# Earlier projection of the decode queries, so that the cached-key dot products start during the second group of prompt tiles

A Trainium2 kernel in Tile, reviewed for correctness before it was run.

## The reference

~~~python
import math, functools
import jax, jax.numpy as jnp
from jax import lax
import numpy as np
D_MODEL = 1024
BATCH = 1
SEQ = 2048
DEPTH = 1
DEC_BATCH = 8
DEC_SEQ = 8
PAST_LEN = 4096
PAGE_SIZE = 128
D_MIX = D_MODEL
HD_A = 64
H_A = (D_MIX // 2) // HD_A
D_A = H_A * HD_A
H_B = 4
DV_B = (D_MIX - D_A) // H_B
DK_B = DV_B // 2
D_B = H_B * DV_B
GATE_RANK = 16
GATE_TAU = 16.0
GLA_CHUNK = 64
DILATED = ((128, 1), (512, 4), (2048, 16))
MAX_WINDOW = 2048
BAND_BLOCK = 128
ROPE_THETA = 10000.0
EPS = 1e-6
SPLIT_SIZES = (D_A, D_A, D_A, H_B * DK_B, H_B * DK_B, D_B, GATE_RANK, D_A, D_B)
D_IN = sum(SPLIT_SIZES)
kernel_name = 'hymba_dilated_swa_gla_step'
def split_points():
    return [int(i) for i in np.cumsum(SPLIT_SIZES)[:-1]]
def rmsnorm(x, g):
    xf = x.astype(jnp.float32)
    y = xf * lax.rsqrt(jnp.mean(xf * xf, axis=-1, keepdims=True) + EPS)
    return (y * g.astype(jnp.float32)).astype(x.dtype)
def rope(x, pos):
    half = x.shape[-1] // 2
    inv_freq = ROPE_THETA ** (-jnp.arange(half, dtype=jnp.float32) / half)
    ang = pos.astype(jnp.float32)[:, None] * inv_freq[None, :]
    cos = jnp.cos(ang)[None, :, None, :]
    sin = jnp.sin(ang)[None, :, None, :]
    xf = x.astype(jnp.float32)
    x1, x2 = xf[..., :half], xf[..., half:]
    return jnp.concatenate([x1 * cos - x2 * sin, x2 * cos + x1 * sin], axis=-1).astype(x.dtype)
def softmax_attend(s, v, out_spec):
    m = jnp.max(s, axis=-1, keepdims=True)
    p = jnp.exp(s - m)
    den = jnp.sum(p, axis=-1)
    o = jnp.einsum(out_spec, p, v) / den[..., None]
    return o, m[..., 0] + jnp.log(den)
def dilated_branch_prompt(q, k, v, window, dil):
    B, S, H, hd = q.shape
    n_keys = window // dil + 1
    lm = S // dil
    nb = -(-lm // BAND_BLOCK)
    lp = nb * BAND_BLOCK
    def by_residue(a):
        a = a.reshape(B, lm, dil, H, hd).transpose(0, 2, 1, 3, 4)
        a = jnp.pad(a, ((0, 0), (0, 0), (0, lp - lm), (0, 0), (0, 0)))
        return a.reshape(B, dil, nb, BAND_BLOCK, H, hd)
    def with_prev(a):
        prev = jnp.concatenate([jnp.zeros_like(a[:, :, :1]), a[:, :, :-1]], axis=2)
        return jnp.concatenate([prev, a], axis=3)
    qr = by_residue(q)
    kk = with_prev(by_residue(k))
    vv = with_prev(by_residue(v))
    qi = jnp.arange(BAND_BLOCK)[:, None] + BAND_BLOCK
    ki = jnp.arange(2 * BAND_BLOCK)[None, :]
    dist = qi - ki
    key_m = (jnp.arange(nb)[:, None, None] - 1) * BAND_BLOCK + ki[None]
    valid = (dist >= 0) & (dist < n_keys) & (key_m >= 0)
    s = jnp.einsum('brnqhd,brnkhd->brnqhk', qr, kk) * (hd ** -0.5)
    s = jnp.where(valid[None, None, :, :, None, :], s, -jnp.inf)
    o, lse = softmax_attend(s, vv, 'brnqhk,brnkhd->brnqhd')
    o = o.reshape(B, dil, lp, H, hd)[:, :, :lm].transpose(0, 2, 1, 3, 4).reshape(B, S, H, hd)
    lse = lse.reshape(B, dil, lp, H)[:, :, :lm].transpose(0, 2, 1, 3).reshape(B, S, H)
    return o, lse
def dilated_branch_sample(q, k_buf, v_buf, window, dil):
    T = q.shape[1]
    W = k_buf.shape[1] - T
    hd = q.shape[-1]
    n_keys = window // dil + 1
    idx = W + jnp.arange(T)[:, None] - dil * jnp.arange(n_keys)[None, :]
    valid = idx >= 0
    idx = jnp.maximum(idx, 0)
    kg = k_buf[:, idx]
    vg = v_buf[:, idx]
    s = jnp.einsum('bthd,btnhd->bthn', q, kg) * (hd ** -0.5)
    s = jnp.where(valid[None, :, None, :], s, -jnp.inf)
    return softmax_attend(s, vg, 'bthn,btnhd->bthd')
def dilated_mixture(results):
    outs = jnp.stack([r[0] for r in results], axis=0)
    lses = jnp.stack([r[1] for r in results], axis=0)
    alpha = jax.nn.softmax(lses, axis=0)
    return jnp.einsum('gblh,gblhd->blhd', alpha, outs)
def attend_prompt(q, k, v):
    qf, kf, vf = (a.astype(jnp.float32) for a in (q, k, v))
    return dilated_mixture([dilated_branch_prompt(qf, kf, vf, w, d) for w, d in DILATED])
def attend_sample(k_past, v_past, q, k, v):
    qf = q.astype(jnp.float32)
    k_buf = jnp.concatenate([k_past.astype(jnp.float32), k.astype(jnp.float32)], axis=1)
    v_buf = jnp.concatenate([v_past.astype(jnp.float32), v.astype(jnp.float32)], axis=1)
    return dilated_mixture([dilated_branch_sample(qf, k_buf, v_buf, w, d) for w, d in DILATED])
def gla_chunked(q, k, v, log_a, s0):
    B, L, H, dk = q.shape
    dv = v.shape[-1]
    c = math.gcd(L, GLA_CHUNK)
    n = L // c
    def to_chunks(a):
        return a.astype(jnp.float32).reshape(B, n, c, H, a.shape[-1]).transpose(1, 0, 3, 2, 4)
    causal = jnp.tril(jnp.ones((c, c), dtype=bool))
    def step(state, xs):
        qc, kc, vc, gc = xs
        b = jnp.cumsum(gc, axis=2)
        diff = b[:, :, :, None, :] - b[:, :, None, :, :]
        decay = jnp.exp(jnp.where(causal[:, :, None], diff, -jnp.inf))
        scores = jnp.einsum('bhtk,bhsk,bhtsk->bhts', qc, kc, decay)
        o = (jnp.einsum('bhts,bhsv->bhtv', scores, vc)
             + jnp.einsum('bhtk,bhkv->bhtv', qc * jnp.exp(b), state))
        b_last = b[:, :, -1]
        state = (jnp.exp(b_last)[..., None] * state
                 + jnp.einsum('bhsk,bhsv->bhkv', kc * jnp.exp(b_last[:, :, None] - b), vc))
        return state, o
    s_fin, o = lax.scan(step, s0.astype(jnp.float32),
                        (to_chunks(q), to_chunks(k), to_chunks(v), to_chunks(log_a)))
    return o.transpose(1, 0, 3, 2, 4).reshape(B, L, H, dv), s_fin
def mixer_layer(x, pos, attend, s0, norm_w, w_in, w_gate_up, b_gate, q_norm_w, k_norm_w,
                gla_norm_w, w_out):
    B, L, _ = x.shape
    h = rmsnorm(x, norm_w)
    z = h @ w_in
    q, k, v, qb, kb, vb, g_lr, gate_a, gate_b = jnp.split(z, split_points(), axis=-1)
    heads = lambda a, nh: a.reshape(B, L, nh, -1)
    q = rope(rmsnorm(heads(q, H_A), q_norm_w), pos)
    k = rope(rmsnorm(heads(k, H_A), k_norm_w), pos)
    v = heads(v, H_A)
    o_a = attend(q, k, v)
    log_a = jax.nn.log_sigmoid((g_lr @ w_gate_up + b_gate).astype(jnp.float32)) / GATE_TAU
    o_b, s_fin = gla_chunked(heads(qb, H_B) * (DK_B ** -0.5), heads(kb, H_B), heads(vb, H_B),
                             heads(log_a, H_B), s0)
    o_b = rmsnorm(o_b, gla_norm_w)
    mixed = jnp.concatenate(
        [o_a.reshape(B, L, D_A) * jax.nn.silu(gate_a.astype(jnp.float32)),
         o_b.reshape(B, L, D_B) * jax.nn.silu(gate_b.astype(jnp.float32))], axis=-1)
    y = x + mixed.astype(x.dtype) @ w_out
    return y, k, v, s_fin
def setup_inputs(seed: int = 0) -> dict:
    key = jax.random.key(seed)
    ks = jax.random.split(key, 13)
    win = min(MAX_WINDOW, PAST_LEN)
    nrm = lambda kk, shape, scale: scale * jax.random.normal(kk, shape, dtype=jnp.float32)
    return {
        'x_prompt': nrm(ks[0], (BATCH, SEQ, D_MODEL), 1.0),
        'x_sample': nrm(ks[1], (DEC_BATCH, DEC_SEQ, D_MODEL), 1.0),
        'cache_k_win': nrm(ks[2], (DEPTH, DEC_BATCH, win, H_A, HD_A), 1.0),
        'cache_v_win': nrm(ks[3], (DEPTH, DEC_BATCH, win, H_A, HD_A), 1.0),
        'state_gla': nrm(ks[4], (DEPTH, DEC_BATCH, H_B, DK_B, DV_B), 1.0),
        'norm_w': 1.0 + nrm(ks[5], (DEPTH, D_MODEL), 0.02),
        'w_in': nrm(ks[6], (DEPTH, D_MODEL, D_IN), D_MODEL ** -0.5),
        'w_gate_up': nrm(ks[7], (DEPTH, GATE_RANK, H_B * DK_B), GATE_RANK ** -0.5),
        'b_gate': nrm(ks[8], (DEPTH, H_B * DK_B), 0.1),
        'q_norm_w': 1.0 + nrm(ks[9], (DEPTH, HD_A), 0.02),
        'k_norm_w': 1.0 + nrm(ks[10], (DEPTH, HD_A), 0.02),
        'gla_norm_w': 1.0 + nrm(ks[11], (DEPTH, DV_B), 0.02),
        'w_out': nrm(ks[12], (DEPTH, D_MIX, D_MODEL), D_MIX ** -0.5),
    }
def reference(x_prompt, x_sample, cache_k_win, cache_v_win, state_gla, norm_w, w_in, w_gate_up,
              b_gate, q_norm_w, k_norm_w, gla_norm_w, w_out):
    bp, sp, _ = x_prompt.shape
    bs, ts, _ = x_sample.shape
    pos_p = jnp.arange(sp)
    pos_s = PAST_LEN + jnp.arange(ts)
    keep_p = min(MAX_WINDOW, sp)
    hp, hs = x_prompt, x_sample
    kp_l, vp_l, sp_l, ks_l, vs_l, ss_l = [], [], [], [], [], []
    for layer in range(DEPTH):
        params = (norm_w[layer], w_in[layer], w_gate_up[layer], b_gate[layer], q_norm_w[layer],
                  k_norm_w[layer], gla_norm_w[layer], w_out[layer])
        s0 = jnp.zeros((bp, H_B, DK_B, DV_B), dtype=jnp.float32)
        hp, kp, vp, st_p = mixer_layer(hp, pos_p, attend_prompt, s0, *params)
        att_s = functools.partial(attend_sample, cache_k_win[layer], cache_v_win[layer])
        hs, kn, vn, st_s = mixer_layer(hs, pos_s, att_s, state_gla[layer], *params)
        kp_l.append(kp[:, sp - keep_p:])
        vp_l.append(vp[:, sp - keep_p:])
        sp_l.append(st_p.astype(state_gla.dtype))
        ks_l.append(kn)
        vs_l.append(vn)
        ss_l.append(st_s.astype(state_gla.dtype))
    return (hp, hs, jnp.stack(kp_l), jnp.stack(vp_l), jnp.stack(sp_l),
            jnp.stack(ks_l), jnp.stack(vs_l), jnp.stack(ss_l))
_drawn_inputs = setup_inputs
def setup_inputs(seed=0):
    import zlib
    import numpy as np
    out = dict(_drawn_inputs(seed))
    spreads = {}
    factors = {'q_norm_w': 62.511, 'gla_norm_w': 18.548}
    for name, (base, spread) in spreads.items():
        noise = np.random.default_rng([zlib.crc32(name.encode()), seed]).standard_normal(out[name].shape)
        drawn = base * np.exp(spread * noise) if base else spread * noise
        out[name] = __import__('jax').numpy.asarray(drawn.astype(out[name].dtype))
    for name, factor in factors.items():
        out[name] = (out[name] * factor).astype(out[name].dtype)
    return out
~~~

## The kernel before

This version passed the check below.

Parts that the change does not touch are left out, as marked.

~~~python
from contextlib import ExitStack
import concourse.bass as bass
import concourse.tile as tile
from concourse import mybir
from concourse._compat import with_exitstack
F32 = mybir.dt.float32
F32R = mybir.dt.float32r
F16 = mybir.dt.float16
BF16 = mybir.dt.bfloat16
I32 = mybir.dt.int32
AF = mybir.ActivationFunctionType
ALU = mybir.AluOpType
AX = mybir.AxisListType
PSUM = bass.MemoryType.PSUM
DRAM = bass.MemoryType.DRAM
P = 128
D = 1024
KT = D // P
NH = 8
HD = 64
S = 2048
NT = S // P
NS = 64
EPS = 1e-6
BIG = 3.0e38
LEVELS = [1, 2, 4, 8, 16, 32, 64]
H_SCALE = 2.0**10
W_SCALE = 2.0**14
Q_SCALE = 2.0**14
K_SCALE = 2.0**11
M_SCALE = 2.0**14
P_SCALE = 2.0**10
V_SCALE = 2.0**-20
BLOCKS = {
# ... lines 35 to 43 left out
def tile_hymba(ctx: ExitStack, tc: tile.TileContext, A: dict):
    nc = tc.nc
    PE, ACT, DVE, POOL, SP = nc.tensor, nc.scalar, nc.vector, nc.gpsimd, nc.sync
    ACT.preload_act_table_set("natural_log_exp_and_others")
    dram = ctx.enter_context(tc.tile_pool(name="dram", bufs=1, space=DRAM))
    def scratch(name, rows, cols):
        return dram.tile([rows, cols], F32, name=name)
    RT = S + NS
# ... lines 52 to 65 left out
    h_d = dram.tile([NT * P, 2 * KT * P], F16, name="h_d")
    kp_d = dram.tile([S, 2 * NH * HD], F16, name="kp_d")
    qp_d = dram.tile([S, 2 * NH * HD], F16, name="qp_d")
    vp_d = dram.tile([S, 2 * NH * HD], F16, name="vp_d")
# ... lines 70 to 79 left out
    cp = ctx.enter_context(tc.tile_pool(name="const", bufs=1))
    def const(name, shape, src, dt=F32, eng=None):
        t = cp.tile(shape, dt, name=name)
        (eng or SP).dma_start(t[:], src)
        return t
    ident = const("ident", [P, P], A["c_ident"])
    nw = const("nw", [P, KT], A["norm_w"][0].rearrange("(k p) -> p k", p=P))
    ident64 = cp.tile([P, 64], F32, name="ident64")
# ... lines 88 to 91 left out
    ones = cp.tile([P, 1], F32, name="ones")
    DVE.memset(ones[:], 1.0)
    ln_h = cp.tile([P, 1], F32, name="ln_h")
    DVE.memset(ln_h[:], 10 * 0.6931471805599453)
    def rsqrt(pool, out, ss, scale, n, w, tag, factor=1.0, eng=None):
        v = pool.tile([P, w], F32, name=f"rv_{tag}", tag=f"rv{w}")
        r = pool.tile([P, w], F32, name=f"rr_{tag}", tag=f"rr{w}")
        a = pool.tile([P, w], F32, name=f"ra_{tag}", tag=f"ra{w}")
        (eng or DVE).tensor_scalar(v[:n], ss, scale, EPS, ALU.mult, ALU.add)
        ACT.activation(r[:n], v[:n], AF.Ln)
        bias = {} if factor == 1.0 else {"bias": ln_h[:n]}
# ... lines 103 to 118 left out
    class gla_core:
        def __init__(self, pools, st, row0, n, C, levels, scan_m, mask, tagp, full=None, keep=None):
            self.keep = keep or (pools[1], 2)
            self.pools, self.st, self.row0, self.n, self.C = pools, st, row0, n, C
            self.levels, self.scan_m, self.mask, self.tagp = levels, scan_m, mask, tagp
            self.full, self.nch = full, n // C
        def load(self):
            gl = self.pools[0]
            row0, n, C, nch, tagp = self.row0, self.n, self.C, self.nch, self.tagp
            zqk = self.zqk = gl.tile([P, nch, 512], F32, name=f"zqk_{tagp}", tag="zqk")
            SP.dma_start(zqk[:C], zqk_d[row0 : row0 + n, :].rearrange("(c p) f -> p c f", p=C))
        def load_gates(self):
            gl = self.pools[0]
            row0, n, C, nch, tagp = self.row0, self.n, self.C, self.nch, self.tagp
            zg = self.zg = gl.tile([P, nch, 16], F32, name=f"zg_{tagp}", tag="zg")
            SP.dma_start(zg[:C], zg_d[row0 : row0 + n, :].rearrange("(c p) f -> p c f", p=C))
        def turn(self):
            gl, gt, ps_t, ps_s, ps_p = self.pools
            n, C, nch, tagp, zqk, zg = self.n, self.C, self.nch, self.tagp, self.zqk, self.zg
            prod = gt.tile([P, nch, 256], F32, name=f"prod_{tagp}", tag="gt", bufs=2)
            POOL.tensor_tensor(prod[:C], zqk[:C, :, 0:256], zqk[:C, :, 256:512], ALU.mult)
            dd = gt.tile([P, nch * 4], F32, name=f"dd_{tagp}", tag="dd")
# ... lines 141 to 144 left out
            Ac = self.Ac = keep.tile(
# ... lines 146 to 153 left out
            kq = keep.tile([P, 2, 2, n], F32, name=f"kq_{tagp}", tag="kqg", bufs=two)
            kT, qT = self.kT, self.qT = kq[:, 0], kq[:, 1]
            gT = keep.tile([17, n], F32, name=f"gT_{tagp}", tag="gT", bufs=two)
            POOL.memset(gT[:], 1.0)
            pg = ps_p.tile([P, 512], F32, name=f"pg_{tagp}", tag="PT")
# ... lines 159 to 161 left out
            for c in range(nch):
                pt = ps_p.tile([P, 512], F32, name=f"ptg_{tagp}_{c}", tag="PT")
# ... lines 164 to 173 left out
        def decay(self):
            gl, gt, ps_t, ps_s, ps_p = self.pools
            n, tagp, gT = self.n, self.tagp, self.gT
            u = ps_p.tile([P, 512], F32, name=f"u_{tagp}", tag="PT")
# ... lines 178 to 182 left out
            la = gt.tile([P, 2, n], F32, name=f"la_{tagp}", tag="gt", bufs=2)
# ... lines 184 to 189 left out
            b = self.b = keep.tile([P, 2, n], F32, name=f"b_{tagp}", tag="bg", bufs=two)
# ... lines 191 to 194 left out
            eb = self.eb = keep.tile([P, 2, n], F32, name=f"eb_{tagp}", tag="eb", bufs=two)
            ACT.activation(eb[:], b[:], AF.Exp, scale=1.0 / 16.0)
        def front(self, li):
            gt, st, n, B = self.pools[1], self.st, self.n, self.levels[li]
            halves = lambda f: f.rearrange("p (m two B) -> p m two B", two=2, B=B)
            M = n // B
            bv = halves(self.b[:].rearrange("p a c -> p (a c)"))
            D = gt.tile([P, 2 * n], F32, name=f"D_{self.tagp}_{B}", tag="D", bufs=2)
# ... lines 203 to 206 left out
            E = st["E"][li % 2]
# ... lines 208 to 224 left out
        def back(self, li):
# ... lines 226 to 228 left out
            sc = ps_s.tile([P, 512], F32, name=f"sc_{self.tagp}_{B}", tag="S")
# ... lines 230 to 258 left out
        def queries(self):
            qe = self.qe = self.keep[0].tile(
# ... lines 261 to 268 left out
        def decayed(self, seg):
            gt, n, tagp = self.pools[1], self.n, self.tagp
            m = 2 * n // seg
            kd = self.kd = gt.tile([P, 2, n], F32, name=f"kd_{tagp}", tag="gt", bufs=2)
# ... lines 273 to 279 left out
        def turned(self):
            gt, ps_t, C, nch, kd = self.keep[0], self.pools[2], self.C, self.nch, self.kd
            pt = ps_t.tile([P, 512], F32, name=f"ptk_{self.tagp}", tag="O")
# ... lines 283 to 286 left out
            kdt = self.kdt = gt.tile([P, nch, 256], F32, name=f"kdt_{self.tagp}", tag="kdt", bufs=1)
            DVE.tensor_copy(kdt[:C].rearrange("p c f -> p (c f)"), pt[:C, : nch * 256])
    def gla_out(gt, O, n, row0, tagp, ss):
        ob = gt.tile([P, 512], F32, name=f"ob_{tagp}", tag="ob", bufs=2)
        ACT.activation(ob[:n], O[:n], AF.Copy)
        SP.dma_start(ob_d[row0 : row0 + n, :], ob[:n])
        for h in range(4):
            jk = gt.tile([P, P], BF16, name=f"obq_{tagp}_{h}", tag="obq", bufs=2)
# ... lines 295 to 306 left out
    def chain(*gens):
        for g in gens:
            yield from g
    WAIT = object()
    def weave(*parts, until=()):
        until = list(until or parts)
        parts = list(parts)
        for p in parts:
# ... lines 315 to 325 left out
    W = S
    with ExitStack() as c1:
        ps_Y, ps_S, ps_P, ps_O = (
            c1.enter_context(tc.tile_pool(name=f"ps_{n}", bufs=2, space=PSUM)) for n in "YSPO"
        )
        kp = c1.enter_context(tc.tile_pool(name="p1c", bufs=1))
        sm = c1.enter_context(tc.tile_pool(name="sm", bufs=2))
        wp = c1.enter_context(tc.tile_pool(name="wp", bufs=3))
        c_in, c_dot, c_first, c_att, c_b3 = (ExitStack() for _ in range(5))
        def right(stack, name, bufs):
            return stack.enter_context(
                tc.tile_pool(name=name, bufs=bufs, side="right", reuse_waits="tile")
# ... lines 338 to 344 left out
        at1 = c_att.enter_context(tc.tile_pool(name="at1", bufs=1))
        sp = c_att.enter_context(tc.tile_pool(name="sp", bufs=3))
        ptp = c_att.enter_context(tc.tile_pool(name="ptp", bufs=3))
        op = c_att.enter_context(tc.tile_pool(name="op", bufs=7))
        ap_ = c_att.enter_context(tc.tile_pool(name="ap", bufs=2))
        vp = c_att.enter_context(tc.tile_pool(name="vp", bufs=11))
        def const1(name, shape, src, dt=F32):
            t = kp.tile(shape, dt, name=name)
# ... lines 353 to 367 left out
        def attend(tag, nh, nb, scores, mask, vf, nmf, denf, OT, pre=None, post=None, neg=-1.0):
            w = nb * P
            t = {}
            def qk():
                s_ps = ps_S.tile([P, 512], F32, name=f"s_{tag}", tag="S")
                s = t["s"] = sp.tile([P, 512], F32, name=f"p_{tag}", tag="s")
                for i in range(nh):
                    prods = scores(i)
                    for n, (q, k) in enumerate(prods):
# ... lines 377 to 379 left out
                        )
                    if nh == 2 or i % 2:
                        yield
                for i in range(nh):
# ... lines 384 to 390 left out
            def tr():
                p_ps = ps_P.tile([P, 512], F32, name=f"t_{tag}", tag="PT")
# ... lines 393 to 398 left out
                pt = t["pt"] = ptp.tile([P, 2, 512], F16, name=f"pt_{tag}", tag="pt")
# ... lines 400 to 402 left out
            def pv():
                for i in range(nh):
                    o_ = OT(i)
                    for n in range(2 * nb):
# ... lines 407 to 410 left out
                        )
                    if nh == 2 or i % 2:
                        yield
                if post:
                    post()
            return [pre, qk, tr, pv]
        def added(out, O):
            o4 = O.rearrange("p (h c d) -> p h c d", c=2, d=HD)
            split_[0] += 2
            l = ptp.tile([P, 4, HD], F32, name=f"ol_{split_[0]}", tag="ol", bufs=1)
# ... lines 421 to 423 left out
        early_ht = ap_.tile([P, 4, 2, D], F16, name="early_ht", tag="kk", bufs=1)
        def fetch(t):
            n = NS if t == "s" else P
            if t in (0, 1, 2, 3):
                if t % 2 == 0:
                    early.append(ap_.tile([P, 2, D], F32, name=f"x_{t}", tag="qq"))
                x = xs[t] = early[-1][:, t % 2]
            elif t == "s":
                x = xs[t] = xp.tile([P, D], F32, name=f"x_{t}", tag="ht", bufs=1)
            else:
                x = wr.tile([P, 2, 528], F32, name=f"x_{t}", tag="wr")[:, :, :512]
# ... lines 435 to 438 left out
        def prep(t):
# ... lines 440 to 445 left out
            if t == "s":
                hs = hps.tile([P, KT, 2 * NS], F16, name="hs")
                hi, lo = hs[:, :, 0:NS], hs[:, :, NS:]
            else:
                hl = hp.tile([P, 2, KT, n], F16, name=f"hl_{u}", tag="hl")
                hi, lo = hl[:, 0], hl[:, 1]
            ss = sm.tile([P, 1], F32, name=f"ss_{u}", tag="ss")
            jk = zp.tile([P, D], BF16, name=f"jk_{u}", tag="z1")
            ACT.activation(as_x(jk[:n]), x[:n], AF.Square, accum_out=ss[:n])
            rs = sm.tile([P, 1], F32, name=f"rs_{u}", tag="rs")
            rsqrt(sm, rs[:n], ss[:n], 1.0 / D, n, 1, f"x{u}", H_SCALE)
            if t != "s":
                if t < 4:
                    ht = early_ht[:, t]
                else:
                    ht = xp.tile([P, 2, D], F16, name=f"ht_{u}", tag="ht", bufs=1)[:]
# ... lines 462 to 472 left out
            for half in range(2):
                pt = ps_P.tile([P, 512], F32, name=f"ptx_{u}_{half}", tag="PT")
# ... lines 475 to 486 left out
        def reload(t):
            hl = hp.tile([P, 2, KT, P], F16, name=f"hr_{t}", tag="hl")
# ... lines 489 to 494 left out
        def spread_max(v, tag):
            pt = ps_P.tile([P, 512], F32, name=f"mx_{tag}", tag="PT")
            PE.transpose(pt[:1, 0:P], v, ident[:])
            m = sm.tile([1, 1], F32, name=f"mm_{tag}", tag="mm")
# ... lines 499 to 504 left out
        def load_w(name, between=(), behind=()):
# ... lines 506 to 510 left out
            mx = sm.tile([P, KT], F32, name=f"wm_{name}", tag="wm")
            for k in range(KT):
                if k % 2 == 0:
                    pair = wr.tile([P, 2, 528], F32, name=f"wr_{name}_{k}", tag="wr")
# ... lines 515 to 523 left out
            for k in range(KT):
# ... lines 525 to 528 left out
                else:
                    tag = {} if name in ("q", "k", "qkb") else {"bufs": 1}
                    jk = zp.tile(
# ... lines 532 to 541 left out
            m1 = sm.tile([P, 1], F32, name=f"w1_{name}", tag="w1")
            DVE.tensor_reduce(m1[:], mx[:], AX.X, ALU.max)
            pw = kp.tile([P, 1], F32, name=f"pw_{name}")
# ... lines 545 to 551 left out
            inv = kp.tile([P, 1], F32, name=f"wi_{name}")
            DVE.tensor_scalar(inv[:], pw[:], 1.0 / (W_SCALE * sh), None, ALU.mult)
            nws = sm.tile([P, KT], F32, name=f"ns_{name}", tag="ns")
            r = sm.tile([P, 1], F32, name=f"pr_{name}", tag="pr")
# ... lines 556 to 558 left out
            w = wp.tile([P, 2, KT, 528], F16, name=f"w_{name}", tag="w")
# ... lines 560 to 571 left out
        gmax = {n_: kp.tile([P, NT + 1], F32, name=f"gmax_{n_}") for n_ in "ab"}
        heads = {}
        def qk_take(nm_, i, g, z, inv, n, t, row0):
            if i == 0:
                zs = xp.tile([P, 2, 512], F32, name=f"zs_{nm_}_{t}", tag="zs", bufs=1)
                ss = sm.tile([P, 2 * NH], F32, name=f"qs_{nm_}_{t}", tag="qs")
                cs = sm.tile([P, 2, 64], F32, name=f"cs_{nm_}_{t}", tag="cs")
# ... lines 579 to 581 left out
            sq = zp.tile([P, 512], F32, name=f"sq_{nm_}_{t}", tag="z1")
# ... lines 583 to 589 left out
        def qk_post(names, n, t):
# ... lines 591 to 593 left out
            rs = sm.tile([P, 2 * NH], F32, name=f"qr_{tag}", tag="qr")
            rsqrt(sm, rs[:n, : g * NH], ss[:n, : g * NH], 1.0 / HD, n, g * NH, tag, eng=POOL)
            i0 = "qk".index(names[0])
            ct = sm.tile([P, 2, 2, 64], F32, name=f"ct_{tag}", tag="ct", bufs=1)
            POOL.tensor_tensor(
# ... lines 599 to 601 left out
            t1 = zp.tile([P, 2, 512], F32, name=f"t1_{tag}", tag="z3", bufs=1)
            t2 = zp.tile([P, 2, 512], F32, name=f"t2_{tag}", tag="z4", bufs=1)
# ... lines 604 to 624 left out
        def post(name, z, inv, n, t):
# ... lines 626 to 628 left out
            if name == "qkb":
                o = zp.tile([P, 512], F32, name=f"zq_{t}", tag="z1")
                ACT.activation(o[:n], z, AF.Copy, scale=inv[:n])
                SP.dma_start(zqk_d[rows, :], o[:n])
            elif name == "g0":
                o = zp.tile([P, 512], F32, name=f"zg0_{t}", tag="z1")
# ... lines 635 to 637 left out
            elif name == "g1":
                o = zp.tile([P, 512], F32, name=f"zg1_{t}", tag="z1")
                ACT.activation(o[:n, :256], z, AF.Copy, scale=inv[:n])
                SP.dma_start(ga_d[rows, 256:512], o[:n, :256])
            elif name == "gb":
                o = zp.tile([P, 512], F32, name=f"zgb_{t}", tag="z2")
                ACT.activation(o[:n], z, AF.Copy, scale=inv[:n])
                SP.dma_start(gb_d[rows, :], o[:n])
            elif name == "vb":
                o = zp.tile([P, 512], F32, name=f"vbs_{t}", tag="z2")
                ACT.activation(o[:n], z, AF.Copy, scale=inv[:n])
                SP.dma_start(vb_d[rows, :], o[:n])
            elif name == "v":
                o = zp.tile([P, 512], F32, name=f"vs_{t}", tag="z2")
# ... lines 652 to 656 left out
                p_ = xp.tile([P, NH, 2, HD], F16, name=f"vp_{t}", tag="vp", bufs=1)
# ... lines 658 to 662 left out
            elif name in ("q", "k"):
                names = name if t in (0, 1, 2, 3) else "qk"
                if qk_take(name, names.index(name), len(names), z, inv, n, t, row0):
                    for nm_, o in qk_post(names, n, t).items():
                        qk_store(nm_, o, n, t, rows)
        def qk_store(nm_, o, n, t, rows):
# ... lines 669 to 675 left out
            p_ = xp.tile([P, NH, 2, HD], F16, name=f"{nm_}p_{t}", tag=f"{nm_}p", bufs=1)
# ... lines 677 to 687 left out
        def sample_sum(acc, w, hs, c0, ncol):
# ... lines 689 to 694 left out
            a = zp.tile([P, 2, 512], F32, name=f"za_{cnt[0]}", tag="z4", bufs=1)[:NS, 0]
# ... lines 696 to 707 left out
        def queries(m, pp):
            q = qs_[m, pp] = ap_.tile([P, 2, 4, 512], F16, name=f"qq_{m}_{pp}", tag="qq")
# ... lines 710 to 714 left out
        def unit(m, pp, br, x):
# ... lines 716 to 721 left out
            else:
                key, prev, dct, nb = (x, m), (x, m - 1), v2, (2 if m else 1)
                sel = sel_k = lambda ap: by4(ap, 512 * m, x)
            swap = nb == 2 and m % 2 == 0 and (br == 2 or x == 0)
            T = {}
            def pre():
# ... lines 728 to 738 left out
                vt = vp.tile(
# ... lines 740 to 747 left out
                T["o"] = op.tile([P, 4, 66], F32, name=f"o_{br}_{m}_{pp}_{x}", tag="o")
            def OT(i):
                if "O" not in T:
                    T["O"] = ps_O.tile([P, 512], F32, name=f"O_{br}_{m}_{pp}_{x}", tag="O")
# ... lines 752 to 781 left out
        def turned3(r):
            for nm_, src, nb in (("q", qp_d, 16), ("k", kp_d, 8)):
                t = b3.tile([P, nb, P], F16, name=f"T3_{nm_}_{r}", tag=f"T{nm_}")
                SP.dma_start_transpose(t[:, 0:8], by16(src, r))
                T3[r][nm_] = t
        def branch3(r):
            T = T3[r]
            def pre():
# ... lines 790 to 797 left out
                T["v"] = b3.tile([P, 1024], F16, name=f"v3_{r}", tag="v3")
                SP.dma_start(T["v"][:], by16(vp_d[:], r))
                for a in range(2):
                    T["o", a] = op.tile([P, 4, 66], F32, name=f"o3_{r}_{a}", tag="o")
            def OT(a, i):
                if ("O", a) not in T:
                    T["O", a] = ps_O.tile([P, 512], F32, name=f"O3_{r}_{a}", tag="O")
# ... lines 805 to 829 left out
        def dot(out, kt, qt, tag):
            sk = sk_state["pool"]
            pr = sk.tile([P, 512], F32, name=f"pr_{tag}", tag="pr", bufs=1)
# ... lines 833 to 840 left out
        def sample_keys(b, t):
            sk = sk_state["pool"]
            qt = sk_state["q", t] = sk.tile([P, 512], F32, name=f"qb_{b}_{t}", tag="qbc")
            SP.dma_start(qt[:], q_s[8 * b + t : 8 * b + t + 1, :].to_broadcast([P, 512]))
            k3 = sk_state["k3", t] = sk.tile([P, 512], F32, name=f"k3_{b}_{t}", tag="k3")
            SP.dma_start(k3[:], ck[b].rearrange("(m r) c -> r m c", r=16)[t])
            if t < 4:
                k2 = sk_state["k2", t] = sk.tile([P, 512], F32, name=f"k2_{b}_{t}", tag="k2")
                SP.dma_start(k2[:], ck[b, W - 512 : W, :].rearrange("(j r) c -> r j c", r=4)[t])
        def sample_scores(b, t):
            if t == 0:
                sk_state["sc"] = sk_state["pool"].tile(
# ... lines 853 to 859 left out
            if t == 7:
                keep_scores(b, sc)
        def scores_of(batches):
            todo = [(b, t) for b in batches for t in (0, 4, 1, 5, 2, 6, 3, 7)]
            def step(i):
# ... lines 865 to 869 left out
        nwa = kp.tile([P, KT], F32, name="nwa")
# ... lines 871 to 878 left out
        nwo = kp.tile([P, KT], F32, name="nwo")
# ... lines 880 to 882 left out
        m3w = at1.tile([P, 384], F32, name="m3w")
        SP.dma_start(m3w[:], A["c_m3"])
        m3c = at1.tile([P, 384], F32, name="m3c")
# ... lines 886 to 892 left out
        tabs = kp.tile([P, 2, 2, 64], F32, name="tabs")
        scl = {n_: kp.tile([P, 1], F32, name=f"scl_{n_}") for n_ in "qks"}
        for nm_, src in (("q", A["q_norm_w"]), ("k", A["k_norm_w"])):
            i = "qk".index(nm_)
            w = tabs[:, 0, i]
            SP.dma_start(w, src.to_broadcast([P, 64]))
# ... lines 899 to 916 left out
        unq = kp.tile([P, 1], F32, name="unq")
        DVE.reciprocal(unq[:], scl["q"][:])
        kk = ap_.tile([P, NH, 4, 2, P], F16, name="kk", tag="kk", bufs=1)
        from collections import deque
        work, side = deque(), deque()
        def pipeline():
            stage = [None] * 3
            def before(item):
                if item[0]:
                    f, item[0] = item[0], None
                    yield from f()
            while True:
                item = work.popleft() if work else None
                if item is None and stage == [None] * 3:
                    yield False
                    continue
                if item:
                    yield from before(item)
                    yield from item[1]()
                if work:
                    yield from before(work[0])
                if stage[2]:
                    yield from stage[2][3]()
                if stage[0]:
                    yield from stage[0][2]()
                stage = [item] + stage[:2]
        pipe = pipeline()
        def pump():
            return next(pipe) is not False
        ahead = {}
        def project(name, tiles):
            w, inv = loaded[name]
            _, ncol = BLOCKS[name]
            halves = [(name, 0, ncol)] if name != "g" else [("g0", 0, 272), ("g1", 272, 256)]
            for t in tiles:
                if (name, t) in ahead:
                    reload(ahead[name, t])
                n = NS if t == "s" else P
                for part, o0, nc_ in halves:
                    acc = ps_Y.tile([P, 512], F32, name=f"acc_{part}_{t}", tag="Y")
                    if t == "s":
                        z = sample_sum(acc, w, hT[t], o0, nc_)
                        yield
                    else:
                        hi, lo = hT[t]
                        z = acc[:, :nc_]
                        cols = slice(o0, o0 + nc_)
                        for k in range(KT):
                            for i, (a_, p_) in enumerate(((hi, 0), (hi, 1), (lo, 0))):
                                PE.matmul(
                                    z, a_[:, k, :], w[:, p_, k, cols],
                                    start=(k == 0 and i == 0), stop=(k == KT - 1 and i == 2),
                                )
                            if k < KT - 1:
                                yield
                    post(part, z, inv, n, t)
                    yield
        def steps(name):
            return (2 if name == "g" else 1) * (NT * KT + 2)
        credit = rate = 0.0
        def dot_next():
            if side:
                side.popleft()()
        def first(m):
            tiles = list(range(4 * m, 4 * m + 4))
            if m == 0:
                for name in "vqk":
                    for t in (["s"] if name == "v" else []) + tiles:
                        yield from project(name, [t])
                        if name == "v":
                            if t == 0:
                                at_once(load_w("q"))
                            elif t == 3:
                                at_once(load_w("k", (), [4, 5, 6]))
                        elif name == "k":
                            fetch(t + 7)
                            prep(t + 4)
                return
            for t in tiles:
                for name in "vqk":
                    if (name, t) == ("q", 15):
                        at_once(load_w("qkb"))
                    yield from project(name, [t])
                    dot_next()
                if t < 9:
                    fetch(t + 7)
                if t < 12:
                    prep(t + 4)
            if m == 1:
                for name in "qk":
                    yield from project(name, ["s"])
        for m in range(4):
            for _ in first(m):
                credit += 3 * rate
                while credit >= 1:
                    credit -= 1
                    pump()
            queries(m, 0)
            for pp in range(2):
                for br in (1, 2):
                    for x in range(4):
                        work.extend(unit(m, pp, br, x))
            rate = 0.62
            if m == 1:
                side.extend(scores_of(range(6)))
        c_first.close()
        order = {"qkb": [12, 13, 14, 15, *range(12)]}
        order.update((n_, list(range(NT))) for n_ in ("g", "gb"))
        uses = [(n_, t) for n_ in order for t in order[n_]]
        ahead.update((u, uses[i + 3][1]) for i, u in enumerate(uses[:-3]) if i)
        b3 = right(c_b3, "b3", 2)
        for r in range(16):
            work.extend(branch3(r))
        def attention():
            while pump():
                yield
        def rest(*names):
            for t in ["s"] + order[names[0]]:
                for name in names:
                    yield from project(name, [t])
        def dots():
            while side:
                side.popleft()()
                yield
        att = [attention(), 5.2 * len(work)]
        host = [rest("qkb"), steps("qkb")]
        weave(host, att, [chain(load_w("g"), load_w("vb")), 4 * KT], [dots(), len(side) + 3])
        c_b3.close()
        c_dot.close()
        c_att.close()
        c_gla = ExitStack()
        gst, gl, gt, gc = (
            c_gla.enter_context(tc.tile_pool(name=n_, bufs=b_, reuse_waits="tile"))
            for n_, b_ in (("gst", 1), ("gl", 2), ("gt", 1), ("gc", 1))
        )
        gpools = (gl, gt, ps_O, ps_S, ps_P)
        masks = gc.tile([P, len(LEVELS), 32], F32, name="gmask")
        scan_m = gc.tile([P, 256], F32, name="scan_m")
        wgu = gc.tile([17, 256], F32, name="wgu")
        def gla_tables():
            SP.dma_start(wgu[:16, :], A["w_gate_up"][0])
            SP.dma_start(wgu[16:17, :], A["b_gate"])
            SP.dma_start(scan_m[:], A["c_scan"])
            for r0 in (0, 64):
                SP.dma_start(
                    masks[r0 : r0 + 64], A["c_gmask"][r0 : r0 + 64, :, r0 // 2 : r0 // 2 + 32]
                )
        Sbd = []
        st = {"wgu": wgu, "E": [], "ks": [], "qbd": []}
        for lst, nm_, shape, m, eng in (
            (st["E"], "E", [P, 3, 256], 2, DVE), (st["ks"], "ks", [P, 512], 3, DVE),
            (st["qbd"], "qbd", [P, 2, 256], 3, DVE), (Sbd, "Sbd", [P, 2, 256], 2, POOL),
        ):
            for i in range(m):
                t = gst.tile(shape, F32, name=f"{nm_}{i}")
                eng.memset(t[:], 0.0)
                lst.append(t)
        full = gst.tile([P, 8, P], F32, name="full")
        POOL.memset(full[:], 0.0)
        mixed = set()
        ob_ss = kp.tile([P, 4 * (NT + 1)], F32, name="ob_ss")
        POOL.memset(ob_ss[:], 1.0)
        def at_heads(t):
            c = 0 if t == "s" else 4 * (t + 1)
            return ob_ss[:, c : c + 4]
        def chunk(core, gc):
            c, r0 = gc % 2, gc * P
            ebv = core.eb[:].rearrange("p a (c s) -> p a c s", s=P)
            vb = vbs.pop(gc)
            old, new = Sbd[gc % 2], Sbd[(gc + 1) % 2]
            U = ps_O.tile([P, 512], F32, name=f"U_{gc}", tag="O")
            for h in range(4):
                p, j = divmod(h, 2)
                PE.matmul(
                    U[64 * j : 64 * j + 64, p * P : (p + 1) * P],
                    core.kdt[:, c, 64 * h : 64 * h + 64], vb[:, h * P : (h + 1) * P],
                    start=True, stop=True,
                )
            O = ps_O.tile([P, 512], F32, name=f"O_{gc}", tag="O")
            for p in range(2):
# ... lines 1097 to 1101 left out
                for j in range(2):
                    h = 2 * p + j
                    PE.matmul(
                        O[:, h * P : (h + 1) * P], full[:, c * 4 + h, :],
                        vb[:, h * P : (h + 1) * P], start=(gc == 0), stop=(gc == 0 or j == 1),
                    )
            for p in range(2):
# ... lines 1109 to 1118 left out
        def fetch_vb(gc):
            vb = vbs[gc] = gl.tile([P, 512], F32, name=f"vb_{gc}", tag="vb")
# ... lines 1121 to 1124 left out
        def gla_prompt():
            NE, NL = S // 256, len(LEVELS)
# ... lines 1127 to 1130 left out
            cores[0].load()
            yield from upto("g0", 1)
            cores[0].load_gates()
            gla_tables()
# ... lines 1135 to 1139 left out
            for e in range(NE + 1):
# ... lines 1141 to 1143 left out
                for s in range(NL + 2):
                    if core and s < NL:
                        core.front(s)
                    if last and s == 0:
                        last.turned()
                        for c in range(2):
                            yield from upto("vb", 2 * e - 2 + c)
                            fetch_vb(2 * e - 2 + c)
                    if core and s >= 2:
# ... lines 1153 to 1160 left out
                    if s == 3 and nxt:
                        yield from upto("g0", 2 * e + 3)
                        nxt.load()
                        nxt.load_gates()
# ... lines 1165 to 1174 left out
        def sample_gla():
# ... lines 1176 to 1178 left out
            g1 = c_sg.enter_context(tc.tile_pool(name="sg1", bufs=1, reuse_waits="tile"))
            scn = g1.tile([P, NS], F32, name="scan_s")
            SP.dma_start(scn[:], A["c_scan_s"])
            bm = g1.tile([NS, 8], F32, name="bm")
            SP.dma_start(bm[:], A["c_bm"])
            yield from upto("g0", "s")
            yield from upto("vb", "s")
            vb = g1.tile([NS, 512], F32, name="vb_s")
            SP.dma_start(vb[:], vb_d[S : S + NS, :])
            own = g1.tile([P, 512], F32, name="own", tag="vx")
# ... lines 1189 to 1215 left out
            for p in range(2):
                qxs = g1.tile([P, 8, 72], F32, name=f"qxs_{p}", tag="qxs")
# ... lines 1218 to 1221 left out
                S0 = g1.tile([P, 8, 256], F32, name=f"S0_{p}", tag="S0")
# ... lines 1223 to 1230 left out
                O = ps_O.tile([P, 512], F32, name=f"O_s{p}", tag="O")
# ... lines 1232 to 1242 left out
                ob = g1.tile([NS, 256], F32, name=f"ob_s{p}", tag="ob")
                ACT.activation(ob[:], O[:NS, 0:256], AF.Copy)
                SP.dma_start(ob_d[S : S + NS, p * 256 : (p + 1) * 256], ob[:])
                for j in range(2):
                    h = 2 * p + j
                    jk = gt.tile([P, P], BF16, name=f"obq_s{h}", tag="obq", bufs=2)
# ... lines 1249 to 1253 left out
                for j in range(2):
# ... lines 1255 to 1257 left out
                    for q in range(2):
                        sq = sd[:, 4 * q : 4 * q + 4, :]
                        vx = g1.tile([NS, 4, P], F32, name=f"vx_{h}_{q}", tag="vx")
# ... lines 1261 to 1270 left out
                        U = ps_O.tile([P, 512], F32, name=f"U_s{h}{q}", tag="O")
# ... lines 1272 to 1282 left out
        def late_dots():
# ... lines 1284 to 1286 left out
            sk_state["pool"] = c_sk.enter_context(
                tc.tile_pool(name="sk3", bufs=2, reuse_waits="tile")
# ... lines 1289 to 1291 left out
            for i in range(len(todo) + 2):
                while "pins" not in st:
                    yield WAIT
                with ExitStack() as order:
# ... lines 1296 to 1304 left out
                    if 0 < i <= len(todo):
                        b, t = todo[i - 1]
                        if t == 0:
                            scs.append(sk_state["pool"].tile(
# ... lines 1309 to 1311 left out
                        for g, k_ in ((1, sk_state["k3", t]), (0, sk_state["k2", t % 4])):
                            pr = sk_state["pool"].tile(
# ... lines 1314 to 1343 left out
        cb = c1.enter_context(tc.tile_pool(name="cb", bufs=2, reuse_waits="tile"))
        cb1 = c1.enter_context(tc.tile_pool(name="cb1", bufs=1, reuse_waits="tile"))
        place = lambda t: slice(0, 1) if t == "s" else slice(t + 1, t + 2)
        p2, smx, smxa = (cb1.tile([P, NT + 1], F32, name=n_) for n_ in ("p2", "smx", "smxa"))
        va = cb1.tile([P, 2], F32, name="va")
        for i, c_ in enumerate((2048.0 / M_SCALE, 1.0 / (P_SCALE * W_SCALE * H_SCALE * V_SCALE))):
            DVE.tensor_scalar(va[:, i : i + 1], powers["v"][:], c_, None, ALU.mult)
        ob_rs = cb1.tile([P, 4 * (NT + 1)], F32, name="ob_rs")
# ... lines 1352 to 1360 left out
        def gates(t, n, rows):
            pool, tag = (cb1, "zs") if t == "s" else (cb, "z")
            z = pool.tile([P, 2, 512], F32, name=f"zl_{t}", tag=tag)
# ... lines 1364 to 1366 left out
            a = cb1.tile([P, 2, 512], F32, name=f"sa_{t}", tag="sa")
# ... lines 1368 to 1377 left out
        def normed(t, n, rows):
            pool, tag = (cb1, "obs") if t == "s" else (cb, "ob")
            ob = pool.tile([P, 512], F32, name=f"obl_{t}", tag=tag)
# ... lines 1381 to 1386 left out
        ident16 = cb1.tile([P, P], F16, name="ident16")
        DVE.tensor_copy(ident16[:], ident[:])
        def parts_of(tag, mix):
            mt = cb.tile([P, 2, D], F16, name=f"mt_{tag}", tag="mt")
# ... lines 1391 to 1393 left out
        def turned(tag, mt):
            mhl = cb.tile([P, 2, KT, P], F16, name=f"mh_{tag}", tag="mh")
            for a in range(2):
                pt = ps_S.tile([P, KT, P], F16, name=f"tm_{tag}_{a}", tag="S")
# ... lines 1398 to 1401 left out
        def sample_parts(mix):
            n = NS
            mh = cb.tile([P, KT, P], F16, name="mh_s", tag="mh")
            for half in (1, 0):
                pt = ps_P.tile([P, 512], F32, name=f"mt_s_{half}", tag="PT")
# ... lines 1407 to 1416 left out
        def finish(tag, n, mixed_parts, xsrc, ydst):
            mh, ml = mixed_parts
            x = cb.tile([P, D], F32, name=f"xr_{tag}", tag="xr")
# ... lines 1420 to 1425 left out
            for nh in range(2):
# ... lines 1427 to 1435 left out
                Y = ps_Y.tile([P, 512], F32, name=f"Y_{tag}_{nh}", tag="Y")
# ... lines 1437 to 1449 left out
        def combine(t):
            rows = slice(t * P, (t + 1) * P)
            oc = cb.tile([P, 3, NH, 66], F32, name=f"oc_{t}", tag="oc")
            for g, src in enumerate((o1_d, o2_d, o3_d)):
                SP.dma_start(oc[:, g].rearrange("p h d -> p (h d)"), src[rows, :])
            mix = cb.tile([P, D], F32, name=f"mix_{t}", tag="mix")
# ... lines 1456 to 1459 left out
            mn = cb.tile([P, NH], F32, name=f"mn_{t}", tag="mn")
            w = cb.tile([P, 3, NH], F32, name=f"w_{t}", tag="w")
            dw = cb.tile([P, 3, NH], F32, name=f"dw_{t}", tag="dw")
# ... lines 1463 to 1476 left out
            for g, eng in ((0, DVE), (1, POOL), (2, POOL)):
                t_ = cb1.tile([P, NH, HD], F32, name=f"tc_{t}_{g}", tag=f"t{g}")
# ... lines 1479 to 1489 left out
        def sample_out():
            mix = cb.tile([P, D], F32, name="mix_s", tag="mix")
            (ga, gw), ob = mixes.pop("s")
            oa = cb1.tile([P, 512], F32, name="oa_s", tag="t1")
            for u in range(2):
                SP.dma_start(oa[:NS, 256 * u : 256 * u + 256], oa_d[NS * u : NS * u + NS, :])
            for i, (a_, b_) in enumerate(((oa, ga), (ob, gw))):
# ... lines 1497 to 1499 left out
                )
            yield from finish("s", NS, sample_parts(mix), x_s, y_s)
        mixes = {}
        def first_mixes():
# ... lines 1504 to 1511 left out
        def prompt_out():
            for t in range(NT):
# ... lines 1514 to 1517 left out
                if t == NT - 1:
                    while "attended" not in mixed:
                        yield WAIT
                    yield from sample_out()
                for i, _ in enumerate(finish(f"{t}", P, mixes.pop(t), x_p[rows, :], y_p[rows, :])):
                    if i == 1 and t + 2 < NT:
# ... lines 1524 to 1529 left out
        inv_o = cb1.tile([P, 2], F32, name="inv_o")
        for nh in range(2):
            DVE.tensor_copy(inv_o[:, nh : nh + 1], loaded[f"o{nh}"][1][:])
        inv_y = cb1.tile([P, NT + 1, 2], F32, name="inv_y")
# ... lines 1534 to 1536 left out
        hm = ss1.tile([P, 4], F32, name="hm")
        SP.dma_start(hm[:], A["c_hm"])
        P3x = ss1.tile([P, 4, 8, 36], F32, name="P3x")
        POOL.memset(P3x[:], 0.0)
        P2x = ss1.tile([P, 4, 4, 36], F32, name="P2x")
        POOL.memset(P2x[:], 0.0)
        qx = ss1.tile([P, 4, 8, 32], F32, name="qx")
        POOL.memset(qx[:], 0.0)
        vs_t = ss1.tile([NS, 512], F32, name="vs_t")
        SP.dma_start(vs_t[:], v_d[S : S + NS, :])
        ksT = ss1.tile([P, 4, NS], F32, name="ksT")
        QUADS = [(u, bb) for u in range(2) for bb in range(2)]
        def sample_new():
            for nm_, src in (("q", q_d), ("k", k_d)):
                x = ssk.tile([NS, 512], F32, name=f"ls_{nm_}", tag="k1")
                SP.dma_start(x[:], src[S : S + NS, :])
                pt = ps_P.tile([P, 512], F32, name=f"ts_{nm_}", tag="PT")
# ... lines 1554 to 1567 left out
        def sample_pair(bp):
            Sc = ss1.tile([P, 2, 128], F32, name=f"Sc_{bp}", tag="Sc")
# ... lines 1570 to 1572 left out
            R = ps_O.tile([P, 512], F32, name=f"R_{bp}", tag="O")
            Scg = ss1.tile([P, 4, 2, 32], F32, name=f"Scg_{bp}", tag="Scg")
# ... lines 1575 to 1594 left out
            for bb in range(2):
                b = 2 * bp + bb
                k1 = ssk.tile([P, 512], F32, name=f"k1_{b}", tag="k1")
                SP.dma_start(k1[:], ck[b, W - 128 : W, :])
                pt = ps_P.tile([P, 512], F32, name=f"tk1_{b}", tag="PT")
# ... lines 1600 to 1603 left out
                k1T = ssk.tile([P, 512], F32, name=f"k1T_{b}", tag="k1T")
# ... lines 1605 to 1608 left out
            sm_ = ss1.tile([P, 448], F32, name=f"sm_{bp}", tag="smask")
            SP.dma_start(sm_[:], A["c_smask"][bp])
            mc = ss1.tile([P, 64], F32, name=f"mc_{bp}", tag="smc")
            SP.dma_start(mc[:], A["c_smult"][bp])
            pr = ss1.tile([P, 448], F32, name=f"spr_{bp}", tag="spr")
            sml = ss1.tile([P, 4], F32, name=f"sml_{bp}", tag="sml")
# ... lines 1615 to 1628 left out
            T = ps_P.tile([P, 512], F32, name=f"T_{bp}", tag="PT")
# ... lines 1630 to 1632 left out
            P1 = ss1.tile([P, P], F32, name=f"P1_{bp}", tag="P1")
            ACT.activation(P1[:], T[:, 0:P], AF.Copy)
            Pn = ss1.tile([NS, P], F32, name=f"Pn_{bp}", tag="Pn")
# ... lines 1636 to 1647 left out
            OS = ps_O.tile([P, 512], F32, name=f"OS_{bp}", tag="O")
# ... lines 1649 to 1673 left out
            for ps, of in src:
                v = ssk.tile([P, 2, 2, 512], F32, name=f"sv_{bp}_{i}", tag="sv", bufs=3)
# ... lines 1676 to 1680 left out
            t_ = ssk.tile([P, 256], F32, name=f"so_{bp}", tag="k1T")
# ... lines 1682 to 1686 left out
            oo = ss1.tile([P, HD], F32, name=f"soo_{bp}", tag="soo")
# ... lines 1688 to 1695 left out
        def sample_attention():
            sample_new()
            for bp in range(4):
                yield from sample_pair(bp)
            mixed.add("attended")
        weave(out, [sample_attention(), 4 * 16])
_INS = [
# ... lines 1703 to 1705 left out
_OUTS = [
# ... lines 1707 to 1712 left out
def _constants():
# ... lines 1714 to 1716 left out
    pos = np.concatenate([np.arange(2048), np.tile(4096 + np.arange(8), 8)]).astype(np.float32)
# ... lines 1718 to 1760 left out
def kernel(**inputs):
    import numpy as _np
    import concourse.bacc as _bacc
    import concourse.tile as _tile
    from concourse import mybir as _mybir
    from concourse.bass_utils import run_bass_kernel_spmd as _run
    nc = _bacc.Bacc("TRN2", target_bir_lowering=False, num_devices=1)
    arrays, aps = {}, {}
    given = {n: _np.ascontiguousarray(inputs[n]) for n in _INS}
    given.update(_constants())
    for name, a in given.items():
        arrays[f"in_{name}"] = a
        aps[name] = nc.dram_tensor(
            f"in_{name}", a.shape, _mybir.dt.from_np(a.dtype), kind="ExternalInput"
        ).ap()
    for name, shape in _OUTS:
        aps[name] = nc.dram_tensor(
# ... lines 1778 to 1784 left out
~~~

## The change

The decode rows' query projection moves from the end of the second prompt group (`m == 1`) to its start. The list of cached-key dot products, `scores_of(range(6))`, is queued right behind it. From tile 5 on, each block projection of that group issues one dot step through `dot_next()`, so this DMA and vector work spreads over more of the projection phase and less is left for the later weave. The decode key projection stays at the end of the group, because only later phases need it.

~~~diff
--- before.py
+++ after.py
@@ -991,21 +991,24 @@
                         elif name == "k":
                             fetch(t + 7)
                             prep(t + 4)
                 return
+            if m == 1:
+                yield from project("q", ["s"])
+                side.extend(scores_of(range(6)))
             for t in tiles:
                 for name in "vqk":
                     if (name, t) == ("q", 15):
                         at_once(load_w("qkb"))
                     yield from project(name, [t])
-                    dot_next()
+                    if m > 1 or t > 4:
+                        dot_next()
                 if t < 9:
                     fetch(t + 7)
                 if t < 12:
                     prep(t + 4)
             if m == 1:
-                for name in "qk":
-                    yield from project(name, ["s"])
+                yield from project("k", ["s"])
         for m in range(4):
             for _ in first(m):
                 credit += 3 * rate
                 while credit >= 1:
@@ -1016,10 +1019,8 @@
                 for br in (1, 2):
                     for x in range(4):
                         work.extend(unit(m, pp, br, x))
             rate = 0.62
-            if m == 1:
-                side.extend(scores_of(range(6)))
         c_first.close()
         order = {"qkb": [12, 13, 14, 15, *range(12)]}
         order.update((n_, list(range(NT))) for n_ in ("g", "gb"))
         uses = [(n_, t) for n_ in order for t in order[n_]]
~~~

## The check

The check is the build for the chip, then a run in the instruction-level simulator with its race detector on. The run must end, and the outputs must be finite and agree with the reference within bounds. The ways it can end:

A. it passes
B. a data race: two accesses to the same memory (SBUF, PSUM or DRAM) that nothing orders, a PSUM bank conflict among them
C. a semaphore race: a wait that different increments can meet, or an increment or clear that is not ordered with a wait and can change what the wait sees
D. deadlock or hang: instructions wait on each other for ever, whether the build finds the cycle, the simulator stops, or the run times out
E. NaN or inf turns up in an output or on the way
F. wrong values: finite, but they differ from the reference by more than the check allows
G. a read of memory that was never written or still holds another tile's data, or an access out of bounds
H. the build refuses the kernel: no space, an operand or instruction that the hardware rules do not allow, or a check of the builder such as low-precision accumulation
I. the chip stops the program with an error

## The review, before the run

**How q and k of the decode rows are coupled (least trusted).** `post` sets `names = name if t in (0, 1, 2, 3) else "qk"`. For `t == "s"`, as for tiles 4 to 15, q and k are therefore a pair.
- `qk_take("q", 0, 2, ...)` allocates `zs`, `ss` and `cs` and takes the first half.
- `qk_take("k", 1, 2, ...)` supplies the second half. Only then do `qk_post` and `qk_store` run.
- `project("q", ["s"])` alone thus leaves the pair open and stores no query.

Before the change, the two "s" projections ran back to back with no other projection in between. Now four prompt tiles (4 to 7), each with its own q/k pair, lie between them.

**Slot count for `zs`.** The tile is `xp.tile([P, 2, 512], ..., tag="zs", bufs=1)`, so there is one slot.
- `zs_q_s` takes the slot when the decode q is evacuated. Its remaining accessors are the k half and `qk_post` for "s", both traced after tile 7.
- `zs_q_4` needs the same slot in the meantime. Its first write must wait for the release of `zs_q_s`.

**Can the scheduler pull the decode k forward?** Two other tags close the cycle.
- Tag `z4`, `bufs=1`, holds both `za_*` of `sample_sum` and `t2_*` of `qk_post`. First writes go in code order, so `t2` of tiles 4 to 7 precedes `za` of the decode k. `t2` of tile 4 needs the contents of `zs_q_4`. The chain is `zs_q_4` → release of `zs_q_s` → decode k → its `za` → `t2` of tile 4 → `zs_q_4`.
- `ps_Y` has two slots under tag "Y". `acc_q_4` and `acc_k_4` cannot be evacuated without `zs_q_4`, so they hold both slots. `acc_k_s` comes later in the same tag and gets none.

Either chain is a closed wait, and slot allocation would find it at build time. The argument assumes that the hidden lines of `qk_take` key `heads` by tile. The `t` parameter passed to both functions supports that. With a single shared key, the decode k would instead meet tile 7's pair or an absent entry.

**The dot products' input.** `sample_keys` loads `q_s[8 * b + t : ...]`. The stored decode query is produced by `qk_store` after the pair completes, at the end of group 1. `dot_next()` already runs for `t > 4` in that group: tiles 5, 6 and 7 with three blocks each give 9 steps. Those loads are traced before the store, so no read-after-write edge can exist, and they would read scratch DRAM that was never written. This is a second, independent fault, which would only appear if the build got through.

**Checked and found safe.**
- Weights: `wp` has three slots for v, q and k. All are still loaded at the start of `first(1)`.
- `hT["s"]` comes from the `hps` pool and was already used by the decode v in group 0. Its later k use is unchanged.
- `sm` tags `qs` and `cs` have two slots. One open decode pair plus the current tile fits, though the next tile rotates onto the held slot, the same shape of problem as `zs`.
- Queue size: the dot list is only consumed earlier. An empty `side` is guarded by `if side`, and `dots()` is given `len(side) + 3`.
- PSUM start/stop flags, matmul shapes and operand dtypes are untouched.
- The attention unit order is unchanged. `queries(m, 0)` reads prompt rows only.

**Chances.** A 3%, B 1%, C 0%, D 78%, E 1%, F 3%, G 9%, H 5%, I 0%.

Forecast: D.

## The result

The version deadlocked.

~~~text
DeadlockException: Deadlock detected!
Tile k3_1_5_3129 (needed by I-3130, InstDMACopy from kernel.py::846) is waiting for a slot of tag 'k3' of pool 'sk' (bufs=2); all of that tag's slots are held by k3_1_1_2984, k3_1_4_2871.
Tile k2_1_2_3272 (needed by I-3273, InstDMACopy from kernel.py::849) is waiting for a slot of tag 'k2' of pool 'sk' (bufs=2); all of that tag's slots are held by k2_1_0_2681, k2_1_1_2986.
Tile zs_q_4_1418 (needed by I-1424, InstActivation from kernel.py::584) is waiting for a slot of tag 'zs' of pool 'xp' (bufs=1); all of that tag's slots are held by zs_q_s_1215.
Tile cs_q_6_2135 (needed by I-2136, InstDMACopy from kernel.py::579) is waiting for a slot of tag 'cs' of pool 'sm' (bufs=2); all of that tag's slots are held by cs_q_5_1785, cs_q_s_1217.
Tile ct_qk_5_1898 (needed by I-1899, InstTensorTensor from kernel.py::598) is waiting for a slot of tag 'ct' of pool 'sm' (bufs=1); all of that tag's slots are held by ct_qk_4_1541.
Tile acc_v_5_1593 (needed by I-1594, InstMatmult from kernel.py::966) is waiting for a slot of tag 'Y' of pool 'ps_Y' (bufs=2); all of that tag's slots are held by acc_k_4_1436, acc_q_4_1332.
Tile x_13_2313 (needed by I-2314, InstDMACopy from kernel.py::436) is waiting for a slot of tag 'wr' of pool 'wr' (bufs=4); all of that tag's slots are held by x_10_1165, x_11_1572, x_12_1931, x_9_1086.
If the tiles on a line above must be live at the same time, raise bufs= for their tag or give some of them another tag.
  line 1781, in kernel: with _tile.TileContext(nc, schedule_with_timeline_sim=True) as tc:
~~~

## The repair

A later version passed the same check. Against the failing version:

~~~diff
--- before.py
+++ after.py
@@ -655,19 +655,19 @@
                     SP.dma_start(v_d[rows, :], o[:n])
                     return
                 p_ = xp.tile([P, NH, 2, HD], F16, name=f"vp_{t}", tag="vp", bufs=1)
                 h, l = p_[:, :, 0], p_[:, :, 1]
                 src = z.rearrange("p (h d) -> p h d", h=NH)
                 ACT.activation(h, src, AF.Copy, scale=V_SCALE)
                 DVE.scalar_tensor_tensor(l, src, V_SCALE, h, ALU.mult, ALU.subtract)
                 SP.dma_start(vp_d[rows, :], p_[:].rearrange("p h a d -> p (h a d)"))
             elif name in ("q", "k"):
-                names = name if t in (0, 1, 2, 3) else "qk"
+                names = name if t in (0, 1, 2, 3, "s") else "qk"
                 if qk_take(name, names.index(name), len(names), z, inv, n, t, row0):
                     for nm_, o in qk_post(names, n, t).items():
                         qk_store(nm_, o, n, t, rows)
         def qk_store(nm_, o, n, t, rows):
             if nm_ == "k":
                 SP.dma_start(kn_s if t == "s" else kw_p[rows, :], o[:n])
             if t == "s":
                 if nm_ == "q":
                     ACT.activation(o[:n], o[:n], AF.Copy, scale=unq[:n])
~~~

## Why

**The fault.** `post` contains `names = name if t in (0, 1, 2, 3) else "qk"`. The decode tile "s" is not in that tuple, so its q and k form a pair: `qk_take` gets index 0 of 2 for q and index 1 of 2 for k. The work guarded by `if qk_take(...)`, that is `qk_post` and `qk_store`, runs for the pair only once k has arrived. The pair's staging tile is `zs`, with `tag="zs", bufs=1`.

The change moved `project("q", ["s"])` to the start of group 1 and left `project("k", ["s"])` at its end. Tiles 4 to 7, each opening a pair of its own, now lie inside the decode pair.

**Code order.** `acc_q_s` and `zs_q_s` come first. Then come `acc_v_4`, `acc_q_4` with `zs_q_4`, and `acc_k_4`. Tiles 5, 6 and 7 follow with three accumulators each, and only then `acc_k_s`.

**The cycle.**
- `zs_q_s` is the earlier tile and holds the only `zs` slot. Its remaining uses are the decode k half and `qk_post`, both after tile 7.
- `zs_q_4` is later and waits for that slot. The message says "waiting for a slot of tag 'zs' ... held by zs_q_s_1215".
- `acc_q_4` and `acc_k_4` feed tile 4's pair. They cannot be drained and hold both slots of "Y".
- `acc_v_5` waits for "Y", as the message also says. Tiles of one tag are first written in code order, so `acc_k_s` stands nine accumulators behind `acc_v_5` and never gets a slot.
- Without `acc_k_s` the decode k is never computed, so `zs_q_s` is never released.

**The other lines of the message.** They are consistent with being consequences.
- `ct_qk_4` is held because tile 4 cannot finish, and `ct_qk_5` waits behind it. `cs_q_6` waits because `cs_q_5` and `cs_q_s` hold that tag.
- The `k3` line and the holder `k2_1_1` fit decode dots that stand behind the missing decode query store. The holder `k2_1_0` belongs to a key whose loads were traced before that store, and why it is still held is not settled.
- For `x_13`, the exact link is not settled, since most of `prep` is left out.

**The repair.** The whole diff is `names = name if t in (0, 1, 2, 3, "s") else "qk"`. Decode q and decode k become singles. `project("q", ["s"])` now takes, post-processes and stores its row at once, so `zs_q_s` can be released before `zs_q_4` needs the slot. That breaks the cycle itself; no buffer count was raised. The queueing of `scores_of(range(6))` and the `t > 4` guard on `dot_next()` are the same in both versions. The version with this one line passed.

**A second fault, hidden by the first (not run).** Tiles 5 to 7 call `dot_next()` nine times before the paired `qk_store` would be traced. Loads of `q_s` traced by those steps would have no earlier write to depend on.

The message fits this in part. No tile of batch 0 is among the listed holders, and `k3_1_0`, which belongs to the ninth key, is not among them either. `k3_1_4`, which belongs to the tenth, is. `k2_1_0`, also of the ninth key, is a listed holder, and the printed code does not show why. The repair also removes this fault, because `qk_store` for q now precedes `side.extend(scores_of(range(6)))`.

The body of `scores_of` and the store to `q_s` are left out, so how the checker would have reported this stays open.

## On a chip

The build stopped at the slot cycle and produced no program, so this fault itself reaches no chip. The circular wait lies in the code's order and slot counts and is not an overcautious check; the Trainium skill's page "Debugging Trainium Hangs" lists an unsatisfiable set of dependencies among the causes of kernel hangs. The hidden early read of the decode query could give wrong dot products if the build got through, but that rests on reading the code and was not run.

## The review in hindsight

The forecast was right, and so was the cause. The deciding step was to read `names = name if t in (0, 1, 2, 3) else "qk"` for `t == "s"` and see that the moved q projection leaves a pair open. That was then set against `bufs=1` of `zs` and the two slots of "Y". The message names the same holders: `zs_q_4` waits behind `zs_q_s`, and "Y" is held by `acc_q_4` and `acc_k_4`. The waiter it lists on "Y" is `acc_v_5`, which comes before the review's `acc_k_s` in that tag.

There is one real flaw. Under "Checked and found safe" the review says of `qs` and `cs` that "the next tile rotates onto the held slot". The message shows `cs_q_5` and `cs_q_s` holding the two `cs` slots together, so tile 5 took a free slot while the decode tile kept its own. The wait appears only at `cs_q_6`. Once released, a slot goes to the tile of its tag that comes next in the code order of first writes, not by position. A place described as having the same problem also does not belong in a list of safe ones.

The other chain, through `z4`, is sound in its order but does not appear in the message, so the run does not confirm it. The count of nine dot steps before the decode query store fits the `k3` line, but does not by itself explain `k2_1_0` among the `k2` holders. The unwritten read it points to was not run.

## What to carry to other kernels

When a call is moved away from its neighbour, check whether the two share state that only the second one closes, such as a staging tile filled in halves. List every tile still open across the new gap and compare it with the slot count of its tag, using the code order of first writes. Then check that each consumer moved forward is traced after the store it reads, since a producer that fires only on the second half has not yet run.
